# A change to a kernel

A Trainium2 kernel in raw Bass. Each change is traced through the code before it is run; then its result is given, and at the end why.

## The inputs

From the reference program:

~~~python
D_MODEL = 1024
BATCH = 1
SEQ = 128
DEPTH = 2
DEC_BATCH = 1
DEC_SEQ = 512
PAST_LEN = 128
GRID_W = 64
MIX_WIDTH = D_MODEL
CONV_CH = D_MODEL // 4
HYENA_CH = D_MODEL // 4
FOURIER_CH = D_MODEL // 4
HEAD_DIM = 64
N_Q_HEADS = (D_MODEL // 4) // HEAD_DIM
N_KV_HEADS = N_Q_HEADS // 2
Q_PER_KV = N_Q_HEADS // N_KV_HEADS
ATT_CH = N_Q_HEADS * HEAD_DIM
IN_COLS = 2 * CONV_CH + 3 * HYENA_CH + FOURIER_CH + (N_Q_HEADS + 2 * N_KV_HEADS) * HEAD_DIM
CONV_WIDTH = 31
SHORT_WIDTH = 3
HYENA_ORDER = 2
HYENA_EMB = 33
HYENA_FFN = 64
HYENA_DECAY_TARGET = 1e-2
HYENA_FAST_PCT = 0.3
HYENA_SLOW_PCT = 1.5
HYENA_SHIFT = 0.05
WINDOW = 128
ATT_BLOCK = 128
ROPE_BASE = 10000.0
N_GROUPS = 4
EXPERTS_PER_GROUP = 8
N_EXPERTS = N_GROUPS * EXPERTS_PER_GROUP
TOP_K = 2
D_EXPERT = 256
MOE_BLOCK = 256
N_MOD = 6
EPS = 1e-6
NEG_INF = -1e30
kernel_name = "hybrid_prefix_diffusion_trunk_step"
~~~

The reference program's inputs, by name, type and shape:

~~~text
x_prompt: float32 [1, 128, 1024]
x_sample: float32 [1, 512, 1024]
cache_k: float32 [1, 2, 128, 2, 64]
cache_v: float32 [1, 2, 128, 2, 64]
c: float32 [1, 1024]
c_ctx: float32 [1024]
ada_w: float32 [2, 1024, 6144]
ada_b: float32 [2, 6144]
norm1_g: float32 [2, 1024]
norm2_g: float32 [2, 1024]
w_in: float32 [2, 1024, 2048]
conv_dw_w: float32 [2, 31, 256]
conv_dw_b: float32 [2, 256]
conv_ln_g: float32 [2, 256]
conv_ln_b: float32 [2, 256]
hy_short_w: float32 [2, 3, 768]
hy_short_b: float32 [2, 768]
hy_fw1: float32 [2, 33, 64]
hy_fb1: float32 [2, 64]
hy_freq1: float32 [2, 64]
hy_fw2: float32 [2, 64, 64]
hy_fb2: float32 [2, 64]
hy_freq2: float32 [2, 64]
hy_fw3: float32 [2, 64, 1024]
hy_fb3: float32 [2, 1024]
hy_d: float32 [2, 2, 256]
attn_sink: float32 [2, 4]
w_out: float32 [2, 1024, 1024]
router_coarse_w: float32 [2, 1024, 4]
router_coarse_b: float32 [2, 4]
router_fine_w: float32 [2, 1024, 32]
router_fine_b: float32 [2, 32]
exp_gate: float32 [2, 32, 1024, 256]
exp_up: float32 [2, 32, 1024, 256]
exp_down: float32 [2, 32, 256, 1024]
norm_f_g: float32 [1024]
~~~

## The kernel

This version passes the check below. Parts that the changes do not touch are left out, as marked.

~~~python
import numpy as np
import concourse.bass as bass
from concourse import mybir
from contextlib import ExitStack
F32 = mybir.dt.float32
I32 = mybir.dt.int32
U32 = mybir.dt.uint32
ALU = mybir.AluOpType
ACT = mybir.ActivationFunctionType
AX = mybir.AxisListType
P = 128
D = 1024
KC = D // P
LS, LP = 512, 128
T = LS + LP
NT = T // P
DEPTH = 2
CH = 256
TAPS = 31
# ... lines 20 to 24 left out
NG, EPG, NE, FE = 4, 8, 32, 256
TOPK = 2
SLOTS = 2
# ... lines 28 to 33 left out
NOVER = (T * TOPK - 1) // BR
NBLK = -(-(NE + NOVER) // SLOTS) * SLOTS
NSTAT = NE - 2 * SLOTS
UNIT = 2 * D
# ... lines 38 to 43 left out
def constants():
# ... lines 45 to 61 left out
    c["mix_s"] = f(tile_rows(np.concatenate([np.cos(g), np.sin(g)], axis=1) / np.sqrt(LS * CH)))
# ... lines 63 to 67 left out
    lo, hi = np.log(1e-2) / 1.5, np.log(1e-2) / 0.3
# ... lines 69 to 89 left out
def trunk(nc, io, out):
    ctx = ExitStack()
    with ctx:
# ... lines 93 to 96 left out
        def at(base, off, *dims):
            n = int(np.prod(dims))
            v = base[:, off:off + n]
            if len(dims) == 1:
                return v
            names = "abcde"[:len(dims)]
            return v.rearrange("p (" + " ".join(names) + ") -> p " + " ".join(names),
                               **{x: d for x, d in zip(names[1:], dims[1:])})
        X = sb("X", [P, NT, D])
        hT = sb("hT", [P, KC, T])
        yT = sb("yT", [P, KC, T])
        ring = sb("ring", [P, 6, UNIT])
        fwd_s = sb("fwd_s", [P, 4, LS])
        inv_s = sb("inv_s", [P, 4, LS])
        mix_s = sb("mix_s", [P, 4, LS])
# ... lines 112 to 212 left out
        units = [ring[:, i, :] for i in range(6)] + [v.rearrange("p q t -> p (q t)") for v in (inv_s, mix_s, fwd_s)] \
            + [hflat[:, i * UNIT:(i + 1) * UNIT] for i in range(2)]
        gu_units = [[(0, 1), (3, 4), (6, 7)], [(0, 1), (3, 4), (6, 7), (9, 10)]]
# ... lines 216 to 221 left out
        ohs = at(work, 6144, 2 * NT, P)
# ... lines 223 to 241 left out
        before = kept(NT + 1, NE)
# ... lines 243 to 249 left out
        over = rt(NE)
# ... lines 251 to 259 left out
        ohw = rt(2 * NT, NBLK + SLOTS)
# ... lines 261 to 268 left out
        wsl = sb("wsl", [P, 2, NBLK + SLOTS])
# ... lines 270 to 272 left out
        ps = ctx.enter_context(nc.psum_tensor("ps", [P, 8, 512], F32))
# ... lines 274 to 281 left out
        tab_in = sem("tab_in")
# ... lines 283 to 287 left out
        w_full = [sem(f"w_full{b}") for b in range(4)]
        a_full = [sem(f"a_full{b}") for b in range(2)]
        a_used = sem("a_used")
# ... lines 291 to 298 left out
        st_dg = sem("st_dg")
# ... lines 300 to 302 left out
        h_act = sem("h_act")
        h_dve = sem("h_dve")
        cv_mm = sem("cv_mm")
        cv_sig = sem("cv_sig")
        cv_glu = sem("cv_glu")
        cv_tap = sem("cv_tap")
# ... lines 309 to 362 left out
        hy_zn = sem("hy_zn")
# ... lines 364 to 387 left out
        g_mm = sem("g_mm")
# ... lines 389 to 419 left out
        y_fin = sem("y_fin")
        per_layer = {s.num: n for s, n in (
# ... lines 422 to 428 stand in the diff
            (at_t, 20), (at_te, 20), (at_pv, 5), (at_o, 20), (yd_ok, 5),
            (hy_lay, 3), (hy_phase, 2), (hy_sine, 2), (hy_f, 10), (hy_raw, 10), (hy_abs, 10), (hy_eo, 10), (hy_norm, 2),
            (hy_rn, 2), (hy_k, 6), (hy_es, 4), (hy_kd, 4), (hy_ke, 2), (hy_sum, 14), (k_out, 32), (k_in, 32),
            (hy_u, 7), (hy_u1, 7), (hy_uc, 7), (hy_zt, 4), (hy_z, 4), (hy_dz, 4), (hy_fz, 10), (hy_ez, 4),
            (hy_y, 6), (hy_inv, 4), (hy_zn, 4),
# ... lines 434 to 436 left out
            (xg_in[0], 8 * NSTAT), (xg_in[1], 8 * NSTAT), (y_out[0], 8 * NSTAT - 16), (y_out[1], 8 * NSTAT - 16),
            (xt_mm, NSTAT), (xe_ok, NSTAT), (g_mm, NSTAT), (sg_ok, NSTAT), (hm_ok, NSTAT), (ht_mm, NSTAT),
            (he_ok, NSTAT), (y_mm, NSTAT), (ye_ok, NSTAT - 1),
            *((s, 16) for s in yc_in), (ro_wm, 1), (yc_half, 16), (yc_sum, 5), (x_new, 5))}
        def nth(l, s, n):
            return per_layer[s.num] * l + n
        CONV_U, FOUR_U, ATT_U, HY_U, OUT_U = 0, 2, 3, 5, 8
# ... lines 444 to 451 stand in the diff
            return n % len(gu_units[l])
        def dn_slot(l, n):
            return n % len(dn_units[l])
        def gu_sem(l, n):
            return w_full[gu_slot(l, n)]
        def dn_sem(l, n):
            return (wd_full + a_full[:1])[dn_slot(l, n)]
        def gu_count(l, n):
            q = gu_slot(l, n)
            return w_count(l, OUT_U + q) + 32 * uses(l, gu_units, q, n + 1)
        def dn_count(l, n):
# ... lines 463 to 477 stand in the diff
                return p - 1
            before_ = [n for n in range(p) if apos[n] == apos[p]]
            return before_[-1] + 1 if before_ else 0
        def norm_event(l, n, t):
            return 10 * l + 5 * n + t
# ... lines 483 to 489 left out
        def filter_parameters(eng, l):
            for dst, src in (
# ... lines 492 to 500 left out
                eng.dma_start(dst, src).then_inc(fpar_in, 16)
        @block.sync
        def _(sp):
            def table(dst, name, done):
                full = dst[:, :] if len(dst.shape) == 2 else dst[:, :, :]
                sp.dma_start(full, io["c_" + name]).then_inc(done, 16)
            def ada_piece(p):
                l, b, k = p // 24, p % 24 // 8, p % 8
                if a_free(p):
                    sp.wait_ge(a_used, a_free(p))
                sp.dma_start(abuf(p, UNIT), io["ada_w"][l].rearrange("(p k) n -> p k n", k=KC)[:, k, UNIT * b:UNIT * (b + 1)]) \
                    .then_inc(a_sem(p), 16)
            def in_unit(l, j):
# ... lines 514 to 528 stand in the diff
                if j == 0:
                    sp.wait_ge(at_mm, nth(l, at_mm, 5))
                else:
                    sp.wait_ge(hy_u, nth(l, hy_u, 2 * j + 1))
                if j == 3:
                    w = io["w_out"][l][3 * CH:4 * CH, :].rearrange("(g r d) n -> g d r n", g=2, r=2)
                    for g in range(2):
                        sp.dma_start(wbuf(OUT_U + j, 2, D)[g * HD:(g + 1) * HD], w[g]).then_inc(w_full[j % 4], 16)
                    return
                w = io["w_out"][l].rearrange("(i p) n -> p i n", p=P)
                sp.dma_start(wbuf(OUT_U + j, 2, D), w[:, 2 * j:2 * j + 2, :]).then_inc(w_full[j % 4], 16)
# ... lines 540 to 542 left out
            def half_turns(l):
                sp.wait_ge(at_ev, nth(l, at_ev, 6))
                sp.wait_ge(cv_glu, nth(l, cv_glu, 2))
# ... lines 546 to 551 left out
            def gate_rows(l, dst):
                sp.wait_ge(gate_out, nth(l, gate_out, 32))
                src = G_dram[l, 0].rearrange("(a g) h c -> a (g h c)", a=1).to_broadcast([P, 2 * D])
                sp.dma_start(dst.rearrange("p g d -> p (g d)"), src).then_inc(gate_in, 16)
            table(feat, "feat", const_in)
            table(sq, "sq", const_in)
            sp.dma_start(X[:, 0:4, :], io["x_sample"][0].rearrange("(t p) d -> p t d", p=P)).then_inc(x_in, 16)
            sp.dma_start(X[:, 4, :], io["x_prompt"][0]).then_inc(x_in, 16)
            for dst, name in ((win, "win"), (fwd_s, "fwd_s"), (fwd_p, "fwd_p")):
                table(dst, name, win_in)
            for p in range(8):
                ada_piece(p)
            for l in range(DEPTH):
                if l == 0:
                    in_unit(l, 0)
                    in_unit(l, 1)
                    for dst, name in ((mix_p, "mix_p"), (mix_c, "mix_c"), (mix_s, "mix_s")):
                        table(dst, name, tab_in)
# ... lines 570 to 577 stand in the diff
                    for dst, name in ((rope, "rope"), (inv_p, "inv_p"), (iota, "iota")):
                        table(dst, name, tab_in)
                    for p in range(8, 18):
                        ada_piece(p)
                    sp.wait_ge(hy_kd, 4)
                    table(inv_s, "inv_s", tab_in)
                in_unit(l, 4)
                in_unit(l, 5)
                if l == 0:
                    for p in range(18, 23):
                        ada_piece(p)
                in_unit(l, 6)
                if l == 0:
                    ada_piece(23)
                ada_piece(24 + 16 * l)
                half_turns(l)
                in_unit(l, 7)
                out_unit(l, 0)
                sp.wait_ge(fo_a, nth(l, fo_a, 4))
                ada_piece(25 + 16 * l)
# ... lines 598 to 603 left out
                ada_piece(26 + 16 * l)
                ada_piece(27 + 16 * l)
                sp.wait_ge(hy_y, nth(l, hy_y, 3))
                spectra(l, 1)
                for p in range(28, 32):
                    ada_piece(p + 16 * l)
                sp.wait_ge(hy_y, nth(l, hy_y, 6))
                gate_rows(l, g1b)
                def gate_up_in(n, e, done):
                    g, u_ = gu_units[l][gu_slot(l, n)]
                    sp.dma_start(units[g], gate[e]).then_inc(done, 16)
                    sp.dma_start(units[u_], up[e]).then_inc(done, 16)
                def down_in(n, e, done):
                    sp.dma_start(units[dn_units[l][dn_slot(l, n)]], down[e]).then_inc(done, 16)
                def gate_up_next(n):
                    gate_up_in(n, l * NE + n, gu_sem(l, n) if n < NSTAT else d_wg[n % SLOTS])
                def down_next(n):
                    down_in(n, l * NE + n, dn_sem(l, n) if n < NSTAT else d_wd[n % SLOTS])
# ... lines 622 to 624 left out
                ahead_g, ahead_d = len(gu_units[l]), len(dn_units[l])
                sp.wait_ge(hy_inv, nth(l, hy_inv, 4))
                sp.wait_ge(a_used, 32 + 16 * l)
# ... lines 628 to 633 stand in the diff
                gates_out(l, 1)
                gate_up_next(1)
# ... lines 636 to 644 left out
                turns = sp.value_load(nturn[0:1, 0:1], min_val=SLOTS, max_val=(NBLK - NSTAT) // SLOTS)
                for n in range(NSTAT + SLOTS - ahead_d):
                    if n + ahead_d == NSTAT and l > 0:
                        sp.wait_ge(over_clear, l)
                    if n + ahead_g < NSTAT + SLOTS:
                        sp.wait_ge(g_mm, nth(l, g_mm, n + 1))
# ... lines 651 to 656 stand in the diff
                        sp.wait_ge(d_g, j * SLOTS + (s - 1))
                        gate_up_in(NSTAT + s, l * NE + e, d_wg[s])
                        sp.wait_ge(d_y, j * SLOTS + (s - 1))
                        down_in(NSTAT + s, l * NE + e, d_wd[s])
                if l + 1 == DEPTH:
                    sp.dma_start(nfb, io["norm_f_g"].rearrange("(a d) -> a d", a=1).to_broadcast([P, D])).then_inc(tab_in, 16)
# ... lines 663 to 668 left out
                for t in range(NT):
                    if t == 0:
                        sp.dma_start(ycomb[0][:, 0, :], yrow[0][:, 0:D]).then_inc(yc_half, 16)
# ... lines 672 to 684 stand in the diff
                    sp.sem_inc(over_clear)
            for t in range(NT):
                sp.wait_ge(y_fin, t + 1)
                dst = out["y_sample"][0, t * P:(t + 1) * P, :] if t < 4 else out["y_prompt"][0]
                sp.dma_start(dst, X[:, t, :]).then_inc(out_st, 16)
# ... lines 690 to 692 left out
        def _(pool):
            def parameters(l):
                for dst, src in (
                        (prm[0:TAPS, :], io["conv_dw_w"][l]),
# ... lines 697 to 707 left out
                    pool.dma_start(dst, src).then_inc(par_in, 16)
# ... lines 709 to 746 left out
            pool.wait_ge(h_act, NT)
            pool.wait_ge(h_dve, NT)
# ... lines 749 to 753 left out
            for l in range(DEPTH):
# ... lines 755 to 767 left out
                if l + 1 < DEPTH:
                    pool.wait_ge(kv_out, 32 * (l + 1))
                    pool.wait_ge(hy_zn, nth(l, hy_zn, 4))
# ... lines 771 to 804 left out
                with pool.Fori(0, turns) as j:
                    for s in range(SLOTS):
# ... lines 807 to 811 left out
                        pool.tensor_copy(icol[:, s, 1:2], tabs[:, 1, bass.ds(j * SLOTS + (s + NSTAT), 1)]).then_inc(d_ic, 1)
# ... lines 813 to 831 left out
        def _(pe):
            mm = nc.tensor.matmul
            tr = nc.tensor.transpose
            def ada(p):
                l, b, k = p // 24, p % 24 // 8, p % 8
                if k == 0 and p:
                    pe.wait_ge(row_ev, 3 * l + b)
                    pe.wait_ge(mods_ok, nth(l, mods_ok, (0, 3, 5)[b]))
                pe.wait_ge(a_sem(p), a_count(p))
                w = abuf(p, UNIT)
                for g in range(4):
                    last = mm(ps[32 * g:32 * g + 32, 5, :], c_act[:, k, :], w[:, 512 * g:512 * g + 512],
                              start=(k == 0), stop=(k == KC - 1))
                last.then_inc(a_used, 1)
# ... lines 846 to 910 left out
            def columns_of_x(l, n, t, banks):
                e = norm_event(l, n, t)
                pe.wait_ge(xn_ok, e + 1)
                rows = ycomb[t][:, 1, :] if l and n == 0 else xn[t % 2]
                for q in range(2):
                    for i in range(4):
                        k, dst = 4 * q + i, ps[:, banks[q], i * P:(i + 1) * P]
                        last = tr(dst, rows[:, k * P:(k + 1) * P], ident)
                    last.then_inc(n_mm, 1)
# ... lines 920 to 922 left out
            ada(0)
# ... lines 924 to 928 left out
            for t in range(2):
                columns_of_x(0, 0, t, ((0, 1), (2, 3))[t % 2])
            ada(1)
# ... lines 932 to 934 left out
            for t in range(2, NT):
                pe.wait_ge(h_act, t - 1)
                pe.wait_ge(h_dve, t - 1)
                columns_of_x(0, 0, t, ((0, 1), (2, 3))[t % 2])
                filter_rows(0, 0, t)
                ada(t)
            for p in range(5, KC):
                ada(p)
# ... lines 943 to 982 stand in the diff
                w = wbuf(FOUR_U, KC, CH)
                pe.wait_ge(cv_glu, nth(l, cv_glu, 2))
                for t in range(NT):
                    for k in range(KC):
                        last = mm(ps[:, t, 0:CH], hT[:, k, of_tile(t)], w[:, k, :], start=(k == 0), stop=(k == KC - 1))
# ... lines 988 to 990 left out
                    elif l == 0:
                        ada(15 + t)
                pe.wait_ge(tab_in, 112 + 32 * l)
                pe.wait_ge(par_ev, 3 * (l + 1))
                pe.wait_ge(fo_xe, nth(l, fo_xe, 5))
                for c in range(2):
                    for e in range(2):
                        for t in range(2):
                            last = mm(ps[:, (6, 7, 0, 3)[2 * c + e], :], fX[:, 2 * e + t, c:CH:2], mix_s[:, 2 * e + t, :],
                                      start=(t == 0), stop=(t == 1))
                        last.then_inc(fo_a, 1)
                        if l == 0:
                            ada(20 + 2 * c + e)
                for c in range(2):
                    mm(ps[:, 1 + c, 0:CH], fX[:, 4, c:CH:2], mix_p[:, 0, :], start=True, stop=True).then_inc(fo_a, 1)
                pe.wait_ge(w_full[3], w_count(l, ATT_U))
                pe.wait_ge(w_full[0], w_count(l, ATT_U + 1))
                wa = [wbuf(ATT_U + h, 4, 512) for h in range(2)]
# ... lines 1009 to 1036 left out
                pe.wait_ge(cv_tap, nth(l, cv_tap, 2 * TAPS))
# ... lines 1038 to 1042 left out
                for j in range(3):
                    pe.wait_ge(w_full[(HY_U + j) % 4], w_count(l, HY_U + j))
# ... lines 1045 to 1067 left out
                def scores(i, m):
                    if i > 0:
                        pe.wait_ge(at_exp, nth(l, at_exp, 4 * (i - 1) + m + 3))
                    lo, hi = max(i - 1, 0), min(i + 2, 4)
# ... lines 1072 to 1079 left out
                    if i < 4:
                        for g in range(2):
                            p0 = HD * g
                            mm(ps[:, 2 * g + m, P:P + (hi - lo) * P], qrope[p0:p0 + HD, m, i * P:(i + 1) * P],
                               krope[p0:p0 + HD, lo * P:hi * P], start=True, stop=True).then_inc(at_s, 1)
# ... lines 1085 to 1088 left out
                for i in range(NT):
                    lo, hi = max(i - 1, 0), min(i + 2, 4)
# ... lines 1091 to 1118 left out
                for o in range(2):
                    for c in range(2):
                        if o:
                            pe.wait_ge(hy_zn, nth(l, hy_zn, c + 1))
# ... lines 1123 to 1154 left out
                pe.wait_ge(hy_zn, nth(l, hy_zn, 4))
                pe.wait_ge(ya_ok, nth(l, ya_ok, 4))
                for j in range(4):
                    pe.wait_ge(w_full[j], w_count(l, OUT_U + j))
                wo = [wbuf(OUT_U + j, 2, D) for j in range(4)]
                def router(t):
                    e = norm_event(l, 1, t)
                    pe.wait_ge(h_act, e + 1)
                    pe.wait_ge(h_dve, e + 1)
                    if t == EARLY:
                        pe.wait_ge(ro_lg, nth(l, ro_lg, 1))
                    for k in range(KC):
                        last = mm(ps[:, 1, 36 * t:36 * t + 36], hT[:, k, t * P:(t + 1) * P], wr[:, k, :],
                                  start=(k == 0), stop=(k == KC - 1))
                    last.then_inc(ro_mm, 1)
                def rows_of_h(t):
                    for q in range(2):
                        for i in range(4):
                            last = tr(ps[:, 2 + q, i * P:(i + 1) * P], hT[:, 4 * q + i, t * P:(t + 1) * P], ident)
# ... lines 1174 to 1177 left out
                for t in range(NT):
                    for h in range(2):
# ... lines 1180 to 1182 left out
                        for k in range(KC):
                            last = mm(ps[:, (4, 6, 7, 0)[n % 4], :], yT[:, k, t * P:(t + 1) * P],
                                      wo[k // 2][:, k % 2, h * HALF:(h + 1) * HALF], start=(k == 0), stop=(k == KC - 1))
                            if k == KC - 1:
# ... lines 1187 to 1192 stand in the diff
                            elif l == 0:
                                pe.wait_ge(mods_ok, nth(1, mods_ok, 3))
                            columns_of_x(l, 1, t - 1, (2, 3))
# ... lines 1196 to 1198 left out
                columns_of_x(l, 1, NT - 1, (7, 0))
# ... lines 1200 to 1208 left out
                for n in range(2 * NT):
                    pe.wait_ge(ro_1h, nth(l, ro_1h, n + 1))
                    last = mm(ps[:, 7, 0:NBLK + SLOTS], ohs[:, n, :], ohb[:, n, :], start=(n == 0), stop=(n == 2 * NT - 1))
                last.then_inc(ro_tm, 1)
# ... lines 1213 to 1222 stand in the diff
                def rows_in(s):
                    for k in range(4):
                        last = tr(ps[:, 0, k * P:(k + 1) * P], xg[:, s, k * P:(k + 1) * P], ident)
                    return last
                def gate_up(s, n):
                    w = [units[i].rearrange("p (k f) -> p k f", k=KC) for i in gu_units[l][gu_slot(l, n)]]
# ... lines 1229 to 1238 left out
                def down(s, n):
                    wd = units[dn_units[l][dn_slot(l, n)]].rearrange("p (k d) -> p k d", k=2)
# ... lines 1241 to 1248 left out
                for n in range(NSTAT):
# ... lines 1250 to 1252 left out
                    gate_up(s, n).then_inc(g_mm, 1)
# ... lines 1254 to 1287 left out
                with pe.Fori(0, turns) as j:
                    for s in range(SLOTS):
# ... lines 1290 to 1292 left out
                        gate_up(s, NSTAT + s).then_inc(d_g, 1)
# ... lines 1294 to 1304 left out
                        down(s, NSTAT + s).then_inc(d_y, 1)
                pe.wait_ge(d_ye, turns * SLOTS + 1)
                if l + 1 < DEPTH:
# ... lines 1308 to 1321 stand in the diff
            def scaled_rows(l, n, t):
                act.wait_ge(st_dg, norm_event(l, n, t) + 1)
                rows = ycomb[t][:, 1, :] if l and n == 0 else xn[t % 2]
                A(rows, X[:, t, :], ACT.Copy, scale=stat[:, 2, n, t:t + 1]).then_inc(xn_ok, 1)
            def statistics(l, n, t, out_):
                e = norm_event(l, n, t)
# ... lines 1328 to 1330 left out
            def modulate(l, n, t, bank):
                e = norm_event(l, n, t)
                g = 0 if t < 4 else 1
                act.wait_ge(n_mm, 2 * e + 1)
                for i in range(4):
                    last = A(hT[:, i, t * P:(t + 1) * P], ps[:, bank, i * P:(i + 1) * P], ACT.Identity,
                             scale=gain[:, l, n, i, g:g + 1], bias=mods[:, l, 2 * n, i, g:g + 1])
                last.then_inc(h_act, 1)
            def ada_rows(l, b):
                act.wait_ge(a_used, 24 * l + 8 * b + 8)
# ... lines 1341 to 1374 left out
            def raw_rows(t):
                act.wait_ge(n_mm, 2 * t + 1)
                A(hT[:, 0:4, t * P:(t + 1) * P], ps[:, (0, 2)[t % 2], :].rearrange("p (k t) -> p k t", k=4), ACT.Copy).then_inc(h_act, 1)
# ... lines 1378 to 1399 left out
            act.wait_ge(h_act, NT)
            act.wait_ge(h_dve, NT)
            for k in range(KC):
                A(hT[:, k, 0:LS], hT[:, k, 0:LS], ACT.Identity, scale=gain[:, 0, 0, k, 0:1],
# ... lines 1404 to 1407 left out
            for l in range(DEPTH):
                for c in range(2):
# ... lines 1410 to 1412 left out
                    elif l == 0:
# ... lines 1414 to 1417 left out
                    act.wait_ge(cv_mm, nth(l, cv_mm, 2 * c + 1))
                    A(sig[:, c, 0:LS], ps[:, 2 + c, :], ACT.Sigmoid).then_inc(cv_sig, 1)
                if l == 0:
# ... lines 1421 to 1427 stand in the diff
                for t in range(NT):
                    act.wait_ge(fo_x, nth(l, fo_x, t + 1))
# ... lines 1430 to 1526 left out
                for t in range(NT):
                    act.wait_ge(x_mid, nth(l, x_mid, 4 * t + 4))
                    if t >= 2:
                        act.wait_ge(n_mm, 2 * norm_event(l, 1, t - 2) + 2)
# ... lines 1531 to 1543 left out
                if l + 1 < DEPTH:
                    act.wait_ge(hy_zn, nth(l, hy_zn, 4))
# ... lines 1546 to 1554 left out
                for n in range(NSTAT):
                    s = n % SLOTS
                    act.wait_ge(g_mm, nth(l, g_mm, n + 1))
# ... lines 1558 to 1566 left out
                    if l + 1 < DEPTH:
                        if n == 3:
                            filter_sine(l + 1, 0)
                        elif n == 5:
                            filter_sine(l + 1, 1)
                        elif 6 <= n < 6 + NT:
                            filter_abs(l + 1, 0, n - 6)
                        elif n in (12, 13):
                            filter_even(l + 1, 0, n - 12)
                        elif n == 14:
                            filter_store(l + 1, 0)
                        elif 15 <= n < 15 + NT:
                            filter_abs(l + 1, 1, n - 15)
                        elif n in (20, 21):
                            filter_even(l + 1, 1, n - 20)
                        elif n == 22:
# ... lines 1583 to 1587 left out
                        act.wait_ge(d_xt, j * SLOTS + (s + 2))
                        rows_out(1 - s).then_inc(d_xe, 1)
# ... lines 1590 to 1603 stand in the diff
            chain = [0]
            def step(ins):
                chain[0] += 1
                ins.then_inc(dchain, 1)
                dve.wait_ge(dchain, chain[0])
# ... lines 1609 to 1612 left out
            def root(l, n, t):
                e = norm_event(l, n, t)
                dve.wait_ge(st_rt, e + 1)
                return V.reciprocal(stat[:, 2, n, t:t + 1], stat[:, 1, n, t:t + 1])
            def modulate(l, n, t, bank):
                e = norm_event(l, n, t)
                g = 0 if t < 4 else 1
                dve.wait_ge(n_mm, 2 * e + 2)
                for i in range(4):
                    last = V.tensor_scalar(hT[:, 4 + i, t * P:(t + 1) * P], ps[:, bank, i * P:(i + 1) * P],
                                           gain[:, l, n, 4 + i, g:g + 1], mods[:, l, 2 * n, 4 + i, g:g + 1], ALU.mult, ALU.add)
                last.then_inc(h_dve, 1)
# ... lines 1625 to 1630 left out
            def gate_row(l, b):
                r0 = 0 if b == 1 else 64
                dve.wait_ge(a_used, 24 * l + 8 * b + 8)
# ... lines 1634 to 1699 left out
            def raw_rows(t):
                dve.wait_ge(n_mm, 2 * t + 2)
                V.tensor_copy(hT[:, 4:8, t * P:(t + 1) * P], ps[:, (1, 3)[t % 2], :].rearrange("p (k t) -> p k t", k=4)) \
                    .then_inc(h_dve, 1)
            dve.wait_ge(const_in, 32)
            filter_sine(0, 0)
            for t in range(NT):
                root(0, 0, t).then_inc(st_dg, 1)
# ... lines 1708 to 1724 left out
            for l in range(DEPTH):
# ... lines 1726 to 1736 left out
                for c in range(2):
                    dve.wait_ge(cv_sig, nth(l, cv_sig, c + 1))
                    dve.wait_ge(cv_mm, nth(l, cv_mm, 2 * c + 2))
                    V.tensor_tensor(glu[:, c, PAD:PAD + LS], ps[:, c, :], sig[:, c, 0:LS], ALU.mult)
                dve.wait_ge(cv_sig, nth(l, cv_sig, 3))
                for c in range(2):
                    V.tensor_tensor(glu[:, c, 2 * PAD + LS:2 * PAD + T], ps[:, 4, c * P:(c + 1) * P], sig[:, c, LS:T],
                                    ALU.mult).then_inc(cv_glu, 1)
                if l == 0:
                    small_parameters(0)
                dve.wait_ge(cv_glu, nth(l, cv_glu, 2))
                dve.wait_ge(par_ev, 3 * (l + 1))
                for j in range(TAPS):
                    if j == 3 or j == 18 and l == 0:
                        conditioning(l, 1 if j == 3 else 2)
                    for c in range(2):
                        if j == 0:
                            V.tensor_scalar(acc[:, c, :], glu[:, c, j:j + CONV], prmT[:, c, j:j + 1],
                                            prmT[:, c, R_DWB:R_DWB + 1], ALU.mult, ALU.add).then_inc(cv_tap, 1)
                        else:
                            dve.wait_ge(cv_tap, nth(l, cv_tap, 2 * j + c - 1))
                            V.scalar_tensor_tensor(out=acc[:, c, :], in0=glu[:, c, j:j + CONV], scalar=prmT[:, c, j:j + 1],
                                                   in1=acc[:, c, :], op0=ALU.mult, op1=ALU.add).then_inc(cv_tap, 1)
                dve.wait_ge(tab_in, 112)
                dve.wait_ge(at_rot, nth(l, at_rot, 64))
                dve.wait_ge(cv_tap, nth(l, cv_tap, 2 * TAPS))
# ... lines 1763 to 1826 left out
                for o in range(2):
# ... lines 1828 to 1859 left out
                    for c in range(2):
# ... lines 1861 to 1867 left out
                        V.tensor_tensor(u[c], u[c], u[2 + 2 * o + c], ALU.mult).then_inc(hy_zn, 1)
# ... lines 1869 to 1918 left out
                for t in range(NT):
# ... lines 1920 to 1929 left out
                    root(l, 1, t).then_inc(st_dg, 1)
# ... lines 1931 to 1969 left out
                for n in range(2 * NT):
                    V.tensor_scalar(ohb[:, n, :], iota[:, 0:NBLK + SLOTS], bk[:, n:n + 1], iota[:, P + n:P + n + 1],
                                    ALU.is_equal, ALU.mult)
                    V.tensor_scalar(ohs[:, n, :], iota[:, 0:P], sr[:, n:n + 1], None, ALU.is_equal).then_inc(ro_1h, 1)
                dve.wait_ge(ro_1h, nth(l, ro_1h, 2 * NT))
                V.scalar_tensor_tensor(out=ohw[:, :, :], in0=ohb[:, :, :], scalar=0.0,
                                       in1=bc(wgt_[:, :, :].rearrange("p q t -> p (q t)"), NBLK + SLOTS),
                                       op0=ALU.is_gt, op1=ALU.mult).then_inc(ro_w, 1)
                eover = ebt[:, 0:NBLK - NE, :]
                step(V.tensor_tensor(eover, row(cum[:, :], NBLK - NE), bc(iota[:, 0:NBLK - NE], NE), ALU.is_le))
                step(V.tensor_reduce(ebf[:, :], eover, AX.X, ALU.add))
                V.tensor_copy(ebi[:, 0:NE], iota[:, 0:NE])
                V.tensor_scalar(ebi[:, NE:NBLK], ebf[:, :], float(NE - 1), None, ALU.min)
                step(V.tensor_scalar(nturn[:, 1:2], cum[:, NE - 1:NE], float(NE - NSTAT + 1), None, ALU.add))
# ... lines 1984 to 1986 left out
                slots = ps[:, 7, 0:NBLK + SLOTS]
# ... lines 1988 to 1990 left out
                step(V.tensor_scalar(tabi[:, 0, :], tabi[:, 1, :], 1, 1, ALU.arith_shift_right, ALU.logical_shift_left))
                step(V.tensor_scalar(tabi[:, 1, :], tabi[:, 1, :], 1, None, ALU.logical_shift_left))
# ... lines 1993 to 1999 stand in the diff
                    step(V.scalar_tensor_tensor(out=geff[:, s, :], in0=g2h[:, 0, :], scalar=columns[:, 0:1], in1=geff[:, s, :],
                                                op0=ALU.mult, op1=ALU.add))
                turns = dve.value_load(nturn[0:1, 0:1], min_val=SLOTS, max_val=(NBLK - NSTAT) // SLOTS)
                for n in range(NSTAT):
                    s = n % SLOTS
                    slot_gates(s, wsl[:, :, n])
# ... lines 2006 to 2009 left out
                    if n + 1 == NSTAT and l > 0:
# ... lines 2011 to 2014 left out
                    V.tensor_tensor(ye[:, s, :], ps[:, 3, :], geff[:, s, :], ALU.mult) \
                        .then_inc(ye_ok if n + 1 < NSTAT else d_ye, 1)
                    if l + 1 < DEPTH:
                        if n == 2:
                            filter_sine(l + 1, 0)
                        elif n == 4:
                            filter_sine(l + 1, 1)
                        elif 6 <= n < 6 + NT:
# ... lines 2023 to 2037 left out
                with dve.Fori(0, turns) as j:
                    for s in range(SLOTS):
                        i = j * SLOTS + (s + 1)
                        V.tensor_copy(wcol[:, s, :], wsl[:, :, bass.ds(j * SLOTS + (s + NSTAT), 1)]).then_inc(d_gf, 1)
# ... lines 2042 to 2060 left out
                for t in range(NT + 2):
                    if t < NT:
# ... lines 2063 to 2074 stand in the diff
                        V.scalar_tensor_tensor(out=X[:, i, :], in0=X[:, i, :], scalar=stat[:, 2, 0, i:i + 1], in1=nfb,
                                               op0=ALU.mult, op1=ALU.mult).then_inc(y_fin, 1)
                    if l + 1 == DEPTH and 1 <= t <= NT:
                        step(root(DEPTH, 0, t - 1))
                    if t < NT:
                        if t == 0:
# ... lines 2081 to 2086 stand in the diff
          "exp_down norm_f_g").split()
OUTPUTS = {"y_prompt": (1, LP, D), "y_sample": (1, LS, D), "state_k": (1, DEPTH, LP, 2, HD),
# ... lines 2089 to 2104 left out
~~~

## The check

Each version is built for the chip and then run in the instruction-level simulator with its race detector on. The run must end, and the outputs must be finite and agree with the reference within bounds. A version can fail by a data race, a semaphore race, a deadlock, NaN or inf, wrong values, a read of memory that it has not written, or a refusal by the build. The simulator fills memory that was never written with NaN and refuses most reads of bytes that still belong to an earlier tile.

## Change 1, to the kernel above

~~~diff
--- before.py
+++ after.py
@@ -422,7 +422,7 @@
             (a_used, 24), (row_ev, 3), (ada_t, 3), (mods_ok, 8), (par_ev, 3),
             (fpar_in, 128), (par_in, 224),
             (st_sq, 10), (st_rt, 10), (st_dg, 10), (n_mm, 20), (h_act, 10), (h_dve, 10),
-            (cv_mm, 4), (cv_sig, 3), (cv_glu, 2), (cv_tap, 2 * TAPS),
+            (cv_mm, 5), (cv_sig, 3), (cv_glu, 2), (cv_tap, 2 * TAPS),
             (ln_mm, 1), (ln_ctr, 2), (ln_sq, 2), (ln_var, 1), (ln_rt, 2), (ln_out, 2), (ya_ok, 4),
             (fo_x, 5), (fo_xe, 5), (fo_a, 6), (fo_ae, 6), (fo_ac, 4), (fo_be, 2), (fo_b, 2), (yc_ok, 2),
             (at_mm, 5), (at_ev, 8), (at_rot, 64), (at_rope, 3), (kv_out, 32), (at_s, 20), (at_max, 5), (at_exp, 20),
@@ -444,8 +444,7 @@
         def wbuf(j, *dims):
             return at(ring[:, j % 4, :], 0, *dims)
         def w_count(l, j):
-            return 16 * (2 + 3 * l + j // 4) + 16 * ((j % 4 == 3) * l + (j == OUT_U + 3)) + l * 32 * uses(0, gu_units, j % 4, NSTAT) \
-                + 16 * l * apos[32:40].count(j % 4)
+            return 16 * (2 + 3 * l + j // 4) + 16 * ((j % 4 == 3) * l + (j == OUT_U + 3)) + l * 32 * uses(0, gu_units, j % 4, NSTAT)
         def uses(l, slots, q, n):
             return len([i for i in range(n) if i % len(slots[l]) == q])
         def gu_slot(l, n):
@@ -463,15 +462,12 @@
             q = dn_slot(l, n)
             earlier = 16 * l * uses(0, dn_units, q, NSTAT) if q < SLOTS else 16 * apos.count(4)
             return earlier + 16 * uses(l, dn_units, q, n + 1)
-        apos = [(4, 5, 0, 1, 2, 3)[p] if p < 6 else (4, 6)[p % 2] if 24 <= p < 32 or p >= 40 else 2 + p % 2 if p in (34, 35)
-                else 4 + p % 2 for p in range(24 * DEPTH)]
+        apos = [(4, 5, 0, 1, 2, 3)[p] if p < 6 else (4, 6)[p % 2] if 24 <= p < 32 or p >= 40 else 4 + p % 2 for p in range(24 * DEPTH)]
         def abuf(p, *dims):
             return at(ring[:, apos[p], :] if apos[p] < 6 else mix_s.rearrange("p q t -> p (q t)"), 0, *dims)
         def a_sem(p):
             return w_full[apos[p]] if apos[p] < 4 else a_full[min(apos[p], 5) - 4]
         def a_count(p):
-            if p >= 32 and apos[p] < 4:
-                return w_count(1, apos[p]) - 16 - 16 * apos[p:40].count(apos[p]) + 16
             return 16 * (len([n for n in range(p) if min(apos[n], 5) == min(apos[p], 5)]) + 1)
         def a_free(p):
             if p in (25, 41):
@@ -514,15 +510,13 @@
                 lo, n, k0, k1 = {0: (0, 512, 0, 4), 1: (0, 512, 4, 8), 2: (1280, 256, 0, 8), 3: (1536, 512, 0, 4),
                                  4: (1536, 512, 4, 8), 5: (512, 256, 0, 8), 6: (768, 256, 0, 8), 7: (1024, 256, 0, 8)}[j]
                 if j in (4, 5):
-                    sp.wait_ge(cv_mm, nth(l, cv_mm, 4))
+                    sp.wait_ge(cv_mm, nth(l, cv_mm, 5))
                 elif j == 6:
                     sp.wait_ge(fo_x, nth(l, fo_x, 5))
                 elif j == 7:
                     sp.wait_ge(at_mm, nth(l, at_mm, 5))
                 elif l == 0:
                     sp.wait_ge(a_used, 3 + j)
-                elif j in (2, 3):
-                    sp.wait_ge(a_used, 33 + j)
                 w = io["w_in"][l].rearrange("(k p) n -> p k n", p=P)
                 sp.dma_start(wbuf(j, k1 - k0, n), w[:, k0:k1, lo:lo + n]).then_inc(w_full[j % 4], 16)
             def out_unit(l, j):
@@ -570,8 +564,6 @@
                 in_unit(l, 2)
                 in_unit(l, 3)
                 if l > 0:
-                    ada_piece(38)
-                    ada_piece(39)
                     table(mix_s, "mix_s", tab_in)
                     table(inv_s, "inv_s", tab_in)
                 if l == 0:
@@ -628,6 +620,10 @@
                 gate_up_next(2)
                 if l:
                     down_next(2)
+                else:
+                    sp.wait_ge(hy_zn, nth(l, hy_zn, 4))
+                    for p in range(32, 40):
+                        ada_piece(p)
                 sp.wait_ge(wo_mm, nth(l, wo_mm, 10))
                 gate_up_next(0)
                 down_next(0)
@@ -651,6 +647,10 @@
                         gate_up_next(n + ahead_g)
                     sp.wait_ge(y_mm, nth(l, y_mm, n + 1))
                     down_next(n + ahead_d)
+                if l + 1 < DEPTH:
+                    sp.wait_ge(g_mm, NSTAT)
+                    in_unit(l + 1, 0)
+                    in_unit(l + 1, 1)
                 with sp.Fori(1, turns) as j:
                     for s in range(SLOTS):
                         e = sp.value_load(ebi[0:1, bass.ds(j * SLOTS + (s + NSTAT), 1)], min_val=0, max_val=NE - 1)
@@ -672,13 +672,6 @@
                         sp.dma_start(ycomb[0][:, 1, :], yrow[0][:, D:2 * D]).then_inc(yc_in[0], 16)
                         continue
                     sp.dma_start(ycomb[t].rearrange("p k d -> p (k d)"), yrow[t]).then_inc(yc_in[t], 16)
-                    if l + 1 < DEPTH and t:
-                        ada_piece(31 + t)
-                if l + 1 < DEPTH:
-                    in_unit(l + 1, 0)
-                    in_unit(l + 1, 1)
-                    ada_piece(36)
-                    ada_piece(37)
                 if l + 1 < DEPTH:
                     sp.wait_ge(over_done, 4 * (l + 1))
                     sp.sem_clear(over_range)
@@ -943,40 +936,56 @@
             filter_spectrum(0, 0, 0)
             ada_columns(0, 0)
             for l in range(DEPTH):
+                wc = [wbuf(CONV_U + h, 4, 512) for h in range(2)]
+                def conv_tile(t):
+                    for n, m in enumerate((2, 0, 3, 1)):
+                        for k in range(KC):
+                            dst = ps[:, m, t * P:(t + 1) * P] if t < NT - 1 else ps[:, 4, m * P:(m + 1) * P]
+                            last = mm(dst, wc[k // 4][:, k % 4, m * P:(m + 1) * P], hT[:, k, t * P:(t + 1) * P],
+                                      start=(k == 0), stop=(k == KC - 1))
+                        if t == NT - 2 or t == NT - 1 and n == 3:
+                            last.then_inc(cv_mm, 1)
+                def tile_modulated(t):
+                    pe.wait_ge(h_act, norm_event(l, 0, t + 1))
+                    pe.wait_ge(h_dve, norm_event(l, 0, t + 1))
                 if l:
-                    pe.wait_ge(h_act, norm_event(l, 0, NT))
-                    pe.wait_ge(h_dve, norm_event(l, 0, NT))
+                    columns_of_x(l, 0, 0, (6, 7))
+                    pe.wait_ge(w_full[0], w_count(l, CONV_U))
+                    pe.wait_ge(w_full[1], w_count(l, CONV_U + 1))
+                    for t in range(1, NT):
+                        tile_modulated(t - 1)
+                        columns_of_x(l, 0, t, (6, 7))
+                        conv_tile(t - 1)
+                    tile_modulated(NT - 1)
+                    conv_tile(NT - 1)
                 else:
                     pe.wait_ge(mods_ok, 3)
-                pe.wait_ge(w_full[0], w_count(l, CONV_U))
-                pe.wait_ge(w_full[1], w_count(l, CONV_U + 1))
-                wc = [wbuf(CONV_U + h, 4, 512) for h in range(2)]
-                for c in range(2):
+                    pe.wait_ge(w_full[0], w_count(l, CONV_U))
+                    pe.wait_ge(w_full[1], w_count(l, CONV_U + 1))
+                for c in range(2 if l == 0 else 0):
                     for m in (2 + c, c):
                         for k in range(KC):
-                            if l == 0 and m == 2:
+                            if m == 2:
                                 pe.wait_ge(hm_act, k + 1)
                                 pe.wait_ge(set_up, 3 + k)
                             lhs = wc[k // 4][:, k % 4, m * P:(m + 1) * P]
                             mm(ps[:, m, :], lhs, hT[:, k, 0:LS], start=(k == 0), stop=(k == KC - 1))
                             last = mm(ps[:, 4, m * P:(m + 1) * P], lhs, hT[:, k, LS:T], start=(k == 0), stop=(k == KC - 1))
                             if k == KC - 1:
-                                last.then_inc(cv_mm, 1)
+                                last.then_inc(cv_mm, 1 + (m == 1))
                             place = 4 * (2 * c + (m < 2)) + k // 2
-                            if l == 0 and k % 2 and place == 0:
+                            if k % 2 and place == 0:
                                 filter_spectrum(0, 0, 1)
-                            elif l == 0 and k % 2 and place == 2:
+                            elif k % 2 and place == 2:
                                 filter_rest(0, 0)
-                            elif l == 0 and k % 2 and 0 <= place - 4 < NT:
+                            elif k % 2 and 0 <= place - 4 < NT:
                                 filter_rows(0, 1, place - 4)
-                            elif l == 0 and k % 2 and place in (10, 12):
+                            elif k % 2 and place in (10, 12):
                                 filter_spectrum(0, 1, place // 2 - 5)
-                            elif l == 0 and k % 2 and place == 14:
+                            elif k % 2 and place == 14:
                                 filter_rest(0, 1)
-                            if l == 0 and k % 4 == 3:
+                            if k % 4 == 3:
                                 ada(8 + place // 2)
-                            elif l and k == KC - 1 and place in (3, 7):
-                                ada(38 + place // 4)
                 if l == 0:
                     small_parameters(0)
                 pe.wait_ge(w_full[2], w_count(l, FOUR_U))
@@ -1187,6 +1196,8 @@
                                 last.then_inc(wo_mm, 1)
                         if l and n == 0:
                             ada_columns(1, 2)
+                        if l == 0 and 1 <= n <= 8:
+                            ada(31 + n)
                         if h == 0 and t >= 1:
                             if t >= 2:
                                 pe.wait_ge(hs_ev, nth(l, hs_ev, 2 * (t - 1)))
@@ -1213,10 +1224,10 @@
                 pe.wait_ge(ro_w, l + 1)
                 for q in range(2):
                     for t in range(NT - 1):
-                        mm(ps[:, 5, 0:NBLK + SLOTS], ohs[:, q * NT + t, :], ohw[:, q * NT + t, :],
+                        mm(ps[:, 6, 0:NBLK + SLOTS], ohs[:, q * NT + t, :], ohw[:, q * NT + t, :],
                            start=(q + t == 0), stop=(q * NT + t == 2 * NT - 2))
                 for q in range(2):
-                    last = mm(ps[:, 5, P:P + NBLK + SLOTS], ohs[:, q * NT + NT - 1, :], ohw[:, q * NT + NT - 1, :],
+                    last = mm(ps[:, 6, P:P + NBLK + SLOTS], ohs[:, q * NT + NT - 1, :], ohw[:, q * NT + NT - 1, :],
                               start=(q == 0), stop=(q == 1))
                 last.then_inc(ro_wm, 1)
                 pe.wait_ge(ro_tok, l + 1)
@@ -1308,14 +1319,6 @@
                     pe.sem_inc(over_done)
                     pe.wait_ge(hy_ke, 2 * (l + 2))
                     pe.wait_ge(par_ev, 3 * (l + 2))
-                    for t in range(NT):
-                        e = norm_event(l + 1, 0, t)
-                        if t >= 2:
-                            pe.wait_ge(h_act, e - 1)
-                            pe.wait_ge(h_dve, e - 1)
-                        columns_of_x(l + 1, 0, t, ((0, 1), (2, 3))[t % 2])
-                        for p in ((), (32,), (33, 34), (35,), (36, 37))[t]:
-                            ada(p)
         @block.scalar
         def _(act):
             A = nc.scalar.activation
@@ -1421,7 +1424,7 @@
                     filter_store(0, 1)
                 else:
                     ada_rows(1, 1)
-                act.wait_ge(cv_mm, nth(l, cv_mm, 4))
+                act.wait_ge(cv_mm, nth(l, cv_mm, 5))
                 A(sig[:, :, LS:T], ps[:, 4, 2 * P:4 * P].rearrange("p (c t) -> p c t", c=2), ACT.Sigmoid).then_inc(cv_sig, 1)
                 if l == 0:
                     ada_rows(0, 1)
@@ -1590,14 +1593,14 @@
                 if l + 1 < DEPTH:
                     act.sem_inc(over_done)
                 A(stat[:, 1, 0, 0:1], epsc[:, :], ACT.Sqrt)
-                for t in range(NT + 2):
-                    if l + 1 < DEPTH and 1 <= t <= NT:
-                        scaled_rows(l + 1, 0, t - 1)
-                    if l + 1 < DEPTH and t >= 2:
-                        modulate(l + 1, 0, t - 2, (0, 2)[t % 2])
+                for t in range(NT + 1):
                     if t < NT:
                         act.wait_ge(x_new, nth(l, x_new, t + 1))
                         statistics(l + 1, 0, t, ycomb[t][:, 1, :])
+                    if l + 1 < DEPTH and t:
+                        modulate(l + 1, 0, t - 1, 6)
+                    if l + 1 < DEPTH and t < NT:
+                        scaled_rows(l + 1, 0, t)
         @block.vector
         def _(dve):
             V = nc.vector
@@ -1993,7 +1996,7 @@
                 V.tensor_tensor(tabs[:, :, :], tabi[:, :, :], halfi[:, 0:1].rearrange("p (a b) -> p a b", b=1)
                                 .to_broadcast([P, 2, NBLK + SLOTS]), ALU.bitwise_or).then_inc(ro_tok, 1)
                 dve.wait_ge(ro_wm, l + 1)
-                step(V.tensor_copy(wsl[:, :, :], ps[:, 5, 0:2 * P].rearrange("p (g n) -> p g n", g=2)[:, :, 0:NBLK + SLOTS]))
+                step(V.tensor_copy(wsl[:, :, :], ps[:, 6, 0:2 * P].rearrange("p (g n) -> p g n", g=2)[:, :, 0:NBLK + SLOTS]))
                 dve.wait_ge(gate_in, nth(l, gate_in, 48))
                 def slot_gates(s, columns):
                     step(V.tensor_scalar(geff[:, s, :], g2h[:, 1, :], columns[:, 1:2], None, ALU.mult))
@@ -2063,12 +2066,7 @@
                         first = yc_in[t] if t else yc_half
                         dve.wait_ge(first, nth(l, first, 16))
                         V.tensor_tensor(X[:, t, :], X[:, t, :], ycomb[t][:, 0, :], ALU.add).then_inc(yc_sum, 1)
-                    if l + 1 < DEPTH:
-                        if 1 <= t <= NT:
-                            root(l + 1, 0, t - 1).then_inc(st_dg, 1)
-                        if t >= 2:
-                            modulate(l + 1, 0, t - 2, (1, 3)[t % 2])
-                    elif t >= 2:
+                    if l + 1 == DEPTH and t >= 2:
                         i = t - 2
                         if i == 0:
                             dve.wait_ge(tab_in, 160)
@@ -2081,6 +2079,10 @@
                             dve.wait_ge(yc_in[t], nth(l, yc_in[t], 16))
                         dve.wait_ge(yc_sum, nth(l, yc_sum, t + 1))
                         V.tensor_tensor(X[:, t, :], X[:, t, :], ycomb[t][:, 1, :], ALU.add).then_inc(x_new, 1)
+                    if l + 1 < DEPTH and 1 <= t <= NT:
+                        modulate(l + 1, 0, t - 1, 7)
+                    if l + 1 < DEPTH and t < NT:
+                        root(l + 1, 0, t).then_inc(st_dg, 1)
 INPUTS = ("x_prompt x_sample cache_k cache_v c c_ctx ada_w ada_b norm1_g norm2_g w_in conv_dw_w conv_dw_b "
           "conv_ln_g conv_ln_b hy_short_w hy_short_b hy_fw1 hy_fb1 hy_freq1 hy_fw2 hy_fb2 hy_freq2 hy_fw3 hy_fb3 "
           "hy_d attn_sink w_out router_coarse_w router_coarse_b router_fine_w router_fine_b exp_gate exp_up "
~~~

### Trace

1. Hunks in order.
- `per_layer`: `cv_mm` goes from 4 to 5.
- `w_count`: the `apos[32:40]` term goes.
- `apos`/`a_count`: pieces 34 and 35 leave ring 2 and 3; pieces 32..39 all use ring 4/5.
- `in_unit`: j 4,5 wait for `cv_mm` 5; the `a_used` wait for layer-1 units 2,3 goes.
- SP: pieces 38, 39 go from layer 1; pieces 32..39 load after `gate_up_next(2)` behind `hy_zn`; units 0,1 of layer 1 load before the overflow `Fori`; tail loads go.
- PE: layer-1 conv becomes per-tile, banks 0..4, with columns in banks 6/7; `ada(32..39)` enters the layer-0 output projection; `ro_wm` moves from bank 5 to 6; the tail columns go.
- ACT/DVE: tail order, `modulate` banks 6 and 7, `wsl` read from bank 6.

2. `cv_mm` totals. Layer 0: m runs 2,0,3,1 and `last.then_inc(cv_mm, 1 + (m == 1))` gives 1,2,3,5. Layer 1: `t == NT - 2` gives one per m at t=3 (1..4), and t=4 gives one at n=3, so 5. The order 2,0,3,1 matches ACT's wait `2 * c + 1` on bank 2+c and DVE's `2 * c + 2` on bank c. The bank-4 read waits for 5. Is an increment of 2 on a matmul legal? The overview in the Trainium skill says compute semaphores step by 1, while its PSUM page only speaks of updates firing on completion; no printed line shows a refusal. A small doubt stays. No wait distinguishes 4 from 5 in layer 0 wrongly, since the last matmul finishes both groups.

3. Weight counts. `w_full[0]` before layer 1: piece 2 (16), units 0,4,8 (48), gate/up for n=0,3..27 (10 uses, 320): 384. `in_unit(1,0)` makes 400; `w_count(1,0)` = 80+320 = 400. `w_full[1]`: 64 + 9·32 = 352, then 368 = 80+288. `w_full[2]`: likewise 368. `w_full[3]`: 16+16+16+32 = 80, then 96 = 80+16. The removed term is right, because no piece above 5 uses a ring slot below 4.

4. Pieces 32..39. `a_free(32)`: last earlier piece in slot 4 is 30, so 31. `a_free(33)`: 23, so 24. `a_free(34)` = 33, `a_free(39)` = 38. SP has waited `a_used` 32 first, so one piece per semaphore is in flight and counts cannot mix. PE runs `ada(31 + n)` at n=1..8, so piece 39 needs `ada(37)`, run at n=6, before `ada(39)` at n=8. SP then waits `wo_mm` 10, raised at n=9, after `ada(39)` in PE order; the tensor-engine page states that matmuls complete in program order. `gate_up_next(1)` refilling ring 3,4 comes later still. Ring 4/5 is not written by `out_unit`, whose slots are 0..3. `a_free(40)` = 39 and `dn_count`'s `apos.count(4)` counts all pieces of both layers, loaded by layer 1's down loads. These agree.

5. Could `ada(32)` block PE? It waits `row_ev` 4 and `mods_ok` 11 at n=1. Formerly PE waited `mods_ok` 11 at n=2, one `wo_mm` later. Lines 1920 to 1929 are left out, so where DVE raises 11 is not visible; the shift is one increment, with `wo_mm` 1 and 2 already raised. For SP's part, `hy_inv`, `hy_zn` and `a_used` 32 all precede the projection's need. No printed cycle.

6. Bank 5 now holds a sum from the projection until `ada_rows(1, 1)`. In that span printed writers are: projection banks 4,6,7,0; columns 2,3 and 7,0; router 1; one-hot tables 7 and now 6; `rows_in` 0; output 3. Banks of `gate_up`, of the hidden-row transposes and of the filter helpers are left out. The filter helpers ran between `ada(8..15)` in layer 0's conv, which also held bank 5 open, so there they leave it alone. Next, `ada(40)` waits `row_ev` 5 and `mods_ok` 13 before clearing.

7. Bank 6 for `ro_wm`. The last projection output there is n=9, read by DVE before the last `x_mid`, on which the router chain and `ro_w` rest. Both groups run one after the other, so the second start clears only bits of a finished group. DVE reads after `ro_wm`, then `step` waits; filter work follows that.

8. Units 0,1 of layer 1. `NSTAT` is 28; overflow experts use slots 28%3=1 (units 3,4) and 29%3=2 (units 6,7). Slot 0 (ring 0,1) is last read by n=27, and `sp.wait_ge(g_mm, NSTAT)` covers it. The overflow loads use `d_wg`, so `w_full[1]` has no pending static wait. Closed.

9. Units 2,3 and the tables, with the `a_used` waits gone. Ring 2, 3, `mix_s` and `inv_s` may be read by overflow experts; SP has `sp.wait_ge(over_done, 4 * (l + 1))`, and PE signals only after `d_ye`. That orders the writes. One side effect: the former waits held the tables until PE had read `ycomb`. The address of `ycomb` is left out. The former ring writes already ran beside live `ycomb`, so it is not in the ring; whether it touches `mix_s` or `inv_s` cannot be decided here.

10. Tail cycle by hand. DVE t=0: both sums, `x_new` 1, `root(0)` waits `st_rt`. ACT t=0: statistics after `x_new`, then `scaled_rows(0)` after `st_dg`. PE: columns 0 into 6,7. DVE t=1: `x_new` 2, `modulate(0)`; ACT t=1: statistics(1), `modulate(0)`, then `scaled_rows(1)`, which needs DVE's `root(1)`, next in DVE order. PE: `tile_modulated(0)` waits both at 11, then columns 1, `conv_tile(0)`. Middle t=3 repeats this with 13. Last: ACT and DVE t=5 modulate tile 4, and PE waits 15 before `conv_tile(4)`. No cycle.

11. Are 6/7 overwritten early? `columns_of_x(l, 0, t)` follows `tile_modulated(t - 1)`, so ACT on 6 and DVE on 7 have finished. While PE fills bank 7, ACT reads only 6 (`2 * e + 1`); DVE waits `2 * e + 2`. Conv banks 0..3 are free after `d_ye` and the ACT chain behind `xn_ok` and `h_act`. Each `start` clears bits of a bank whose earlier tiles are complete, data kept, as the PSUM page says. Tile 4 uses bank 4 while ACT and DVE read 0..3: different banks.

12. The `sig` writes and the `glu` products in layer 1 follow `cv_mm` 1, raised in `conv_tile(3)`, after columns 4 have read `ycomb`. Units 4,5 into ring 0,1 wait for `cv_mm` 5, the last read of `wc`. In the final layer the DVE branch `if l + 1 == DEPTH and t >= 2` is the old one; ACT loses one empty trip.

13. Weighing: counts, ring slots, banks and the tail handshake all close on printed lines. Remaining risks are unseen bank-5 users in the expert loop, the `ycomb` address against the earlier table loads, and the increment of 2. The riskiest new access is the early load into ring 0/1, closed by `sp.wait_ge(g_mm, NSTAT)`. The forecast is a pass.

Verdict before the run: it passes the check (chance of passing: 75 in 100).

### Result

The version passed the check. It also gave the right result on a Trainium2 chip.

## Why change 1 passed

A near version failed with a data race:

~~~text
RaceCondition: Single-core race (core 0)
WRITE(inv_s) without proper synchronization with prior op WRITE(inv_s) that updates d_wg1 to 16, but this WRITE only waited on d_wg1 >= 0. Both are SDMA packets (numbered per (queue, engine) ring, over the whole run, in the order their producers registered them): prior is packets on HWDGE queue of SP (qSPDynamicHW) engines 0,1,2,3,4,5,6,7,8,9,10,11,12,13,14,15 (#166 on engine 0); current is packets on HWDGE queue of SP (qSPDynamicHW) engines 0,1,2,3,4,5,6,7,8,9,10,11,12,13,14,15 (#170 on engine 0): same ring (engine 0), but no packet from #166 up to (not including) #170 carries DMB or WB, and  [cut]
[cut]
~~~

From that version to this one (the hunks that bear on the fault; 4 others are left out):

~~~diff
--- before.py
+++ after.py
@@ -444,6 +444,4 @@
         def wbuf(j, *dims):
             return at(ring[:, j % 4, :], 0, *dims)
-        def conv_w(l, h):
-            return at(units[6 + h] if l else ring[:, h, :], 0, 4, 512)
         def w_count(l, j):
             return 16 * (2 + 3 * l + j // 4) + 16 * ((j % 4 == 3) * l + (j == OUT_U + 3)) + l * 32 * uses(0, gu_units, j % 4, NSTAT)
@@ -522,5 +519,5 @@
                     sp.wait_ge(a_used, 3 + j)
                 w = io["w_in"][l].rearrange("(k p) n -> p k n", p=P)
-                sp.dma_start(conv_w(l, j) if j < 2 else wbuf(j, k1 - k0, n), w[:, k0:k1, lo:lo + n]).then_inc(w_full[j % 4], 16)
+                sp.dma_start(wbuf(j, k1 - k0, n), w[:, k0:k1, lo:lo + n]).then_inc(w_full[j % 4], 16)
             def out_unit(l, j):
                 if j == 0:
@@ -653,4 +649,5 @@
                     down_next(n + ahead_d)
                 if l + 1 < DEPTH:
+                    sp.wait_ge(g_mm, NSTAT)
                     in_unit(l + 1, 0)
                     in_unit(l + 1, 1)
~~~

The riskiest move is loading units 0 and 1 of layer 1 before SP's overflow loop, while expert weights still occupy other slots. With `NSTAT` 28 and three gate/up slots in layer 0, `28 % 3` gives units 3, 4 and `29 % 3` gives units 6, 7 (`inv_s`, `mix_s`). `wbuf(j, k1 - k0, n)` puts the new loads in ring 0 and 1, whose last gate/up reader is expert 27 (`27 % 3` = 0); `sp.wait_ge(g_mm, NSTAT)` covers that read.

The near version sent them through `conv_w` to `units[6 + h]`: `inv_s` for unit 0 and `mix_s` for unit 1. The preload for 29, issued at n = 26, had just been issued to `units[6]` under `d_wg[1]`. The message reports exactly a prior `WRITE(inv_s)` raising `d_wg1` to 16 and a later one that waited only for 0. The message names no source line, but of the printed writes to `inv_s` after that preload only `in_unit(1, 0)` has no wait in front of it that rests on the preload: the overflow loop waits on `d_g` and the layer-1 tables on `over_done`.

The deciding rule is the DMA page's: a DMA's write is not ordered after an earlier DMA's write on the same queue, and a wait that rests on the first one's completion semaphore orders them. The message agrees, finding the same ring and no barrier. The passing version gives the two loads different bytes there, and reloads the tables `inv_s` and `mix_s` for layer 1 only behind `sp.wait_ge(over_done, 4 * (l + 1))`.

The trace in hindsight. The forecast was right. Step 8 decided it: it placed the overflow experts in units 3, 4 and 6, 7, the new loads in ring 0 and 1, and named the `g_mm` wait; the near version broke just that separation. Step 6's list of printed writers is incomplete: it omits `rows_of_h` (banks 2 and 3) and layer 1's columns (6, 7) and convolution (0 to 4), none of which is bank 5. Recounted: 400, 368, 368 and 96 for the four weight semaphores, 11, 13 and 15 for the modulation waits, row 5 and mods 13 for `ada(40)`. Steps 5, 6 and 9 leaned on left-out lines: the `mods_ok` rise, bank-5 users in the expert loop, the address of `ycomb`. The simulator pass settles these for the checker, and the correct chip run shows no harm in that run. Step 2's doubt about a matmul increment of 2 is settled by both runs.

To carry over. When a weight load is moved ahead of a loop whose first loads are already in flight, work out which slots those loads took, and check that the moved load writes other bytes or waits until the weights in those slots have been read; queue order does not order a DMA's write after an earlier DMA's write.
